# A change to a kernel

A Trainium2 kernel in raw Bass. Each change is traced through the code before it is run; then its result is given, and at the end why.

## The inputs

From the reference program:

~~~python
D_MODEL = 1024
BATCH = 1
SEQ = 512
DEPTH = 1
EPS = 1e-6
N_MOD = 6
CONV_WIDTH = D_MODEL
CONV_KERNEL = 31
MLSTM_HEADS = 4
MLSTM_HEAD_DIM = D_MODEL // MLSTM_HEADS
MLSTM_WIDTH = MLSTM_HEADS * MLSTM_HEAD_DIM
QK_CONV = 4
CHUNK = 64
D_FF = ((8 * D_MODEL + 3 * 256 - 1) // (3 * 256)) * 256
N_GLU = 2 * CONV_WIDTH
N_QK = 2 * MLSTM_WIDTH
N_V = MLSTM_WIDTH
N_O = MLSTM_WIDTH
N_IF = 2 * MLSTM_HEADS
N_MERGE = 2 * D_MODEL
N_IN = N_GLU + N_QK + N_V + N_O + N_IF + N_MERGE
IN_SPLITS = (N_GLU, N_GLU + N_QK, N_GLU + N_QK + N_V, N_GLU + N_QK + N_V + N_O,
             N_GLU + N_QK + N_V + N_O + N_IF)
F_BIAS_OFFSET = N_GLU + N_QK + N_V + N_O + MLSTM_HEADS
DEPTH_2 = 2
N_MIXERS = 3
BLOCK = 128
ROPE_THETA = 500000.0
ROPE_FRAC = 4
NEG_INF = -1e30
A_HEADS = 8
A_QK_DIM = 128
A_ROPE_DIM = A_QK_DIM // ROPE_FRAC
A_NOPE_DIM = A_QK_DIM - A_ROPE_DIM
A_V_DIM = 128
A_KV_RANK = 256
IDX_HEADS = 16
IDX_DIM = 64
TOPK_MAX = 256
B_HEADS = 16
B_KV_HEADS = 4
B_WINDOW = 128
def setup_inputs(seed=0):
    out = dict(first_inputs(seed))
    for name, value in second_inputs(seed + 1).items():
        if name != "x":
            out[name + "_2"] = value
    return out
def setup_inputs(seed=0):
    import zlib
    import numpy as np
    out = dict(_drawn_inputs(seed))
    spreads = {}
    factors = {'conv_dw_b': 5.385,
     'conv_ln_b': 8.0,
     'b_conv_pw': 5.262,
     'qk_conv_b': 8.0,
     'mlstm_norm_g': 3.018,
     'g_mem_2': 8.0,
     'g_final_2': 8.7,
     'a_kv_norm_2': 8.0,
     'b_sinks_2': 30.759,
     'f_conv_b_2': 17.639,
     'g_ffn_2': 8.0}
    for name, (base, spread) in spreads.items():
        noise = np.random.default_rng([zlib.crc32(name.encode()), seed]).standard_normal(out[name].shape)
        drawn = base * np.exp(spread * noise) if base else spread * noise
        out[name] = __import__('jax').numpy.asarray(drawn.astype(out[name].dtype))
    for name, factor in factors.items():
        out[name] = (out[name] * factor).astype(out[name].dtype)
    return out
~~~

## The kernel

This version passes the check below. Parts that the changes do not touch are left out, as marked.

~~~python
from contextlib import ExitStack
import concourse.bass as bass
import concourse.mybir as mybir
import numpy as np
F32 = mybir.dt.float32
F32R = mybir.dt.float32r
I32 = mybir.dt.int32
ACT = mybir.ActivationFunctionType
ALU = mybir.AluOpType
AX = mybir.AxisListType.X
P = 128
T = 512
TB = T // P
D = 1024
DT = D // P
HEADS = 4
KW = 31
QW = 4
FF = 2816
FT = FF // P
# ... lines 21 to 23 left out
IDX_HEADS = 16
# ... lines 25 to 27 left out
NEG = -1e30
OUTSIDE = -3.0e38
CHOSEN = -3.2e38
SLOT = DT * 2 * P
# ... lines 32 to 42 stand in the diff
    ("a_mem", 2), *ffn_stages(0), ("a_keys", 1), ("a_idx", 4), ("a_kv", 1), ("a_qmem", 1), ("a_q", 4), ("a_uk", 1), ("a_uv", 1),
    ("a_out", 8), *ffn_stages(1),
# ... lines 45 to 47 left out
PIECES = {"a_mem": 0, "b_mem": 0, "a_keys": 4, "a_uk": 2, "gates": 2, **{f"ffn{k}_up{part}": 2 for k in range(3) for part in range(len(PARTS))}}
SPLIT = {"a_uk", "a_uv", "a_out", "b_out", "glu", "qk", "a_q", "a_idx", "a_keys", "a_kv", "a_qmem", "b_q", "b_k", "b_v", "b_qmem", "gates", "v", "o", "merge_mlstm", "merge_conv", "conv_pw", "mix_out"} | {name for k in range(3) for name, _ in ffn_stages(k)}
def job_table():
    first, loaded, split, before, n, count = {}, {}, [], [], 0, [0, 0]
    for name, jobs in STAGES:
        first[name] = n
# ... lines 54 to 60 left out
FIRST, LOADED, JOB_SPLIT, SPLITS_BEFORE = job_table()
JOB_STAGE = [name for name, jobs in STAGES for _ in range(jobs)]
def slot_before(n):
    n -= 2
    while JOB_STAGE[n] in NO_SLOT:
# ... lines 66 to 72 left out
def seven_at(k, part, i):
    return k in SEVEN and (0 if part else 2) <= i < PARTS[part][1] // 2
def upper_counts():
    n, at = 1, {}
    def did(*event):
        nonlocal n
        n += 1
        at[event] = n
    for k in range(3):
        if k and k in SEVEN:
            for c in range(2):
                did(k, "tokens", c)
        for part, (_, tiles) in enumerate(PARTS):
            if seven_at(k, part, 0):
                for e in range(6):
                    did(k, part, 0, e)
            for i in range(tiles // 2):
                if i == 0 and seven_at(k, part, 0):
                    did(k, part, 0, "first")
                if seven_at(k, part, i + 1):
# ... lines 93 to 107 stand in the diff
    for k in SEVEN:
        at[k] = n
        n += 4
        for part, (_, tiles) in enumerate(PARTS):
            for i in range(-1, tiles // 2):
                if seven_at(k, part, i + 1) and (i >= 0 or part):
                    at[k, part, i + 1] = n
                    n += 4
                if seven_at(k, part, i) and k == 0:
# ... lines 117 to 126 stand in the diff
           ("g_last", 8), ("kv_g", 2), ("fconv_w", 2 * FT * 3), ("fconv_b", 2 * FT), ("sinks", B_HEADS),
           ("b_if", 1)]
# ... lines 129 to 145 left out
    for name, half, heads in (("rot32", 16, 1), ("rot64", 8, 2)):
# ... lines 147 to 195 left out
    def did(self, ins):
        ins.then_inc(self.sem, 1)
        self.n += 1
    def settle(self, but=0):
# ... lines 200 to 207 left out
def build(nc, io):
    ctx = ExitStack()
    with ctx:
# ... lines 211 to 215 left out
        xT = sb("xT", [P, DT, T])
# ... lines 217 to 230 left out
        mod = sb("mod", [P, 6 * DT])
# ... lines 232 to 285 left out
        w_split = [split_region(f"w_split{p}", 2, DT * 2 * P) for p in range(2)]
# ... lines 287 to 292 left out
        hid = [split_region("hid_hi", PARTS[0][1], T)]
# ... lines 294 to 306 left out
        token_rows = lambda x: x.rearrange("p (a n b) -> p n a b", a=2, n=2)
        tokens_of = lambda c: token_halves[c // (DT // 2)][:, :, 2 * (c % (DT // 2)):2 * (c % (DT // 2)) + 2, :]
# ... lines 309 to 321 left out
        RING = 4
# ... lines 323 to 355 left out
        banks = [ctx.enter_context(nc.psum_tensor(f"bank{i}", [P, T], F32)) for i in range(8)]
        weights_in = [sem("weights_in0"), sem("weights_in1")]
# ... lines 358 to 360 left out
        hi_ready = [sem("hi_ready0"), sem("hi_ready1")]
        lo_ready = [sem("lo_ready0"), sem("lo_ready1")]
        product_done = [sem("product_done0"), sem("product_done1")]
        bank_free = [sem("bank_free0"), sem("bank_free1")]
        act_steps, dve_steps, pool_steps = sem("act_steps"), sem("dve_steps"), sem("pool_steps")
        S = {n: sem(n) for n in (
            "start_ready mix_square0 mix_square1 rows_inverse rows_spread half_upper half_lower rows_ready "
            "mem_square mem_ready x_then_odd_rot_in ada_rows_done ada_rows_copied ada_first_done ada_begun ada_summed ada_copied ada_cols_done "
            "slot_zeroed gate_cum gate_ready cols_in cons_in consts_in pos_in half_in vbias_sums mem_in out_written pads_zero silu_c_ready modg_ready angle_then_sum_ready "
            "square_ready square_used root_ready norm_ready norm_scaled norm_hi hid_hi_ready hid_ready sig_ready qk_raw conv4_begun conv4_ready conv_begun conv_taken "
            "softplus_then_sums_upper g_turned_then_products decay_ready g_cols_ready nm_ready em_ready "
# ... lines 372 to 388 left out
        def slot(p, kc, n):
            return wslots[:, p * SLOT:p * SLOT + kc * n].rearrange("p (c n) -> p c n", n=n)
        JOBS = dict(STAGES)
        SIZE = {name: (OUT_K * P if name in ("a_out", "b_out") else DT * 2 * P) for name in SPLIT}
# ... lines 393 to 399 stand in the diff
            n0 = FIRST[name]
            assert JOBS[name] % 2 == 0
            with eng.Fori(first, JOBS[name] // 2 if end is None else end) as i:
                for u in range(2):
                    yield i, u, (n0 + u) % 2, (n0 + u) // 2 + i
# ... lines 405 to 408 left out
        def one(name, j):
            n = FIRST[name] + j
            return n % 2, n // 2
# ... lines 412 to 421 left out
        TILES_BEFORE, NORM_NO = {}, {}
        for k, (name, _, _) in enumerate(NORMS):
# ... lines 424 to 426 left out
        LATE_TILES = {name: k * DT for k, name in enumerate(("a_mix", "ffn1", "b_mix", "ffn2"))}
        LATE_NO = {name: k for k, name in enumerate(LATE_TILES)}
        AFTER_FFN = ("a_mix", "b_mix", "last")
# ... lines 430 to 433 left out
        def norm_act(act, name, src, ready=0):
# ... lines 435 to 450 left out
        def norm_split(act, name, shift=None, first=0, end=DT):
            for c in range(first, end):
                n = SPLIT_TILES_BEFORE[name] + c
                act.wait_ge(S["norm_scaled"], n + 1)
                src = banks[6 + n % 2][:]
                if shift is None:
                    ins = nc.scalar.activation(h_split[0][:, c, :], src, ACT.Copy)
                else:
                    ins = nc.scalar.activation(h_split[0][:, c, :], src, ACT.Identity, bias=shift(c))
                ins.then_inc(S["norm_hi"], 1)
        def late_gain(name, c):
            if name == "a_mix":
# ... lines 463 to 469 stand in the diff
            nc.scalar.activation(halves(h_split[0][:, j, :]), plain(down_bank(name, j)[:]), ACT.Identity,
                                 scale=late_gain(norm, j)).then_inc(S["late_hi"], 1)
        def late_squares(act, norm, name, j):
            p, use = one(name, j)
            n = LATE_TILES[norm] + j
            src = plain(down_bank(name, j)[:])
# ... lines 476 to 489 left out
        def late_dve(dve, steps, norm, name, gate=None):
# ... lines 491 to 547 left out
        def norm_dve(dve, steps, name, src, dst, gain, shift=None):
# ... lines 549 to 565 left out
        def norm_dve_split(dve, steps, name, src, gain, shift=None):
# ... lines 567 to 648 left out
        plain = lambda bank: bank.rearrange("p (b a) -> p a b", a=2)
        halves = lambda x: x.rearrange("p (a b) -> p a b", a=2)
        block = ctx.enter_context(nc.Block())
        @block.sync
        def _(sp):
# ... lines 654 to 659 left out
            def load(name, kc, width, pieces, also=None):
                n0, split = FIRST[name], name in SPLIT
                first = 0 if n0 and all(JOB_SPLIT[slot_before(n0 + u)] == split for u in range(2)) else 1
                if first:
                    for i, u, p, use in turn_of(name, 0):
                        if n0:
                            slot_free(n0 + u)
                        fetch(name, kc, width, pieces, i, u, p)
                        if also:
                            also(i, u, p)
                for i, u, p, use in pairs(sp, name, first):
                    if split:
                        sp.wait_ge(lo_ready[p], SPLITS_BEFORE[n0 + u] + i)
                    else:
                        sp.wait_ge(product_done[p], use)
                    fetch(name, kc, width, pieces, i, u, p)
                    if also:
                        also(i, u, p)
# ... lines 678 to 684 left out
            def cut(w, lo, hi, n):
                return w[:, :, lo:hi].rearrange("p c (j n) -> p c j n", n=n)
            def load_one(name, j, kc, width, pieces):
                p, use = one(name, j)
                slot_free(FIRST[name] + j)
                for lo, hi, src in pieces:
                    sp.dma_start(slot(p, kc, width)[:, :, lo:hi], src).then_inc(weights_in[p], 16)
            def load_ffn(k, w_up, w_down):
                up = w_up.rearrange("(c p) n -> p c n", p=P)
                down = w_down.rearrange("(c p) n -> p c n", p=P)
# ... lines 695 to 701 stand in the diff
                if j >= 2:
                    slot_free(FIRST["glu"] + j)
                sp.dma_start(slot(p, 1, DT * 2 * P)[:, 0, :], io["w_glu"][j]).then_inc(weights_in[p], 16)
            for half in range(2):
                sp.dma_start(xT[:, 4 * half:4 * half + 4, :].rearrange("p a b -> p (a b)"),
                             io["x"][:, 4 * T * half:4 * T * (half + 1)]).then_inc(x_first_in[half], 16)
            for c in range(DT):
                sp.dma_start(ada_first[c], io["w_ada_first"][c]).then_inc(ada_first_in[c], 16)
                if c == 0:
                    src, dst, half = first_glu
# ... lines 712 to 775 left out
        def _(pe):
# ... lines 777 to 809 left out
            def product_of(bank, w, x, start, stop):
                return nc.tensor.matmul(bank[:], w, woven(x), start=start, stop=stop)
            def split_job(p, kc, width, rhs, waits, tiles=2, split=None, between=(), late=None):
                between = list(between)
                w = [(split or w_split)[p][:, part, 0:kc * width].rearrange("p (c n) -> p c n", n=width) for part in range(2)]
                order = [(m, c) for c in range(kc) for m in range(tiles)] if waits else [(m, c) for m in range(tiles) for c in range(kc)]
                for m, c in order:
                    if waits and m == 0:
                        pe.wait_ge(S[waits[0]], waits[1] + c + 1)
                    for wp, hp in ((0, 0), (0, 1), (1, 0)):
                        last = product_of(banks[2 * p + m], w[wp][:, c, m * P:(m + 1) * P], rhs(c, hp),
                                         c == 0 and wp + hp == 0, c == kc - 1 and wp == 1)
                    if between and (m * kc + c) % 2 == 1:
                        between.pop(0)()
                    if late and (m, c) == (1, 5):
# ... lines 825 to 831 stand in the diff
                def tiles(q, first, end):
                    for c in range(first, end):
                        pe.wait_ge(S[waits[0]], waits[1] + c + 1)
                        for wp, hp in ((0, 0), (0, 1), (1, 0)):
                            last = product_of(banks[2 * p + (q != p)], w[q][wp][:, c, :], rhs(c, hp), c == 0 and wp + hp == 0, c == kc - 1 and wp == 1)
                    if end == kc:
# ... lines 838 to 851 stand in the diff
                pe.wait_ge(bank_free[q], use + 1)
                for e, bank, at, tokens in ((0, 7, 0, 2), (1, 7, 1, 0), (2, 6, 1, 1), (4, 6, 0, (0, 0)), (3, 2 * q, 1, (1, 1)), (5, 2 * q, 0, (1, 0)), (6, 2 * q + 1, 0, 3)):
                    if e < 6:
                        pe.wait_ge(S["sums_lower"], LOWER[unit] + e + 1)
                    else:
                        pe.wait_ge(lo_ready[q], SPLITS_BEFORE[FIRST[name] + 2 * i] + 1)
# ... lines 858 to 868 left out
            def up_part(k, part):
                name = f"ffn{k}_up{part}"
                for i in range(JOBS[name] // 2):
                    if i == part == 0:
                        waits = ("late_ready", LATE_TILES[f"ffn{k}"]) if k else ("norm_ready", TILES_BEFORE["ffn0"])
# ... lines 874 to 896 left out
            def start_split(name, j):
                p, use = one(name, j)
                pe.wait_ge(lo_ready[p], SPLITS_BEFORE[FIRST[name] + j] + 1)
                pe.wait_ge(bank_free[p], use + 1)
                return p
# ... lines 902 to 970 left out
                    last = nc.tensor.matmul(banks[7][:, at:at + 1], ada_sums[:, m * P:(m + 1) * P], con("one", 1), start=True, stop=True)
# ... lines 972 to 1103 left out
                        nc.tensor.matmul(banks[6][32 * q:32 * q + 32, 0:P], con("one", 32), probs_t[:, j, q * P:(q + 1) * P],
                                         start=(j == 0), stop=(j == q))
# ... lines 1106 to 1180 left out
            split_product("mix_out", DT, 2 * P, lambda c, part: mixed_split[part][:, c, :], ("mixed_lo_ready", 0))
            memory_kv("a_mem", 0, lambda: stage_mean("ffn0", 2))
# ... lines 1183 to 1189 stand in the diff
                return bank_free[p], use + 2
            def rotations(tiles, name, rows, done, source):
# ... lines 1192 to 1361 left out
                last = nc.tensor.matmul(banks[4][:, b:b + 1], rstd[0:1, b * P:(b + 1) * P], con("one", 1, 1), start=True, stop=True)
# ... lines 1363 to 1395 left out
                    nc.tensor.matmul(banks[7][:], con("one"), wslots[:, 0:T], start=True, stop=True)
# ... lines 1397 to 1412 left out
        def _(act):
# ... lines 1414 to 1416 left out
            act.sem_inc(S["hid_ready"], 2)
# ... lines 1418 to 1430 left out
            def split_job(n):
                p, size = n % 2, SIZE[JOB_STAGE[n]]
                act.wait_ge(weights_in[p], LOADED[n])
                if n >= 2:
                    act.wait_ge(product_done[p], slot_before(n) // 2 + 1)
                nc.scalar.activation(split_of(JOB_STAGE[n], p)[:, 0, 0:size], slot(p, 1, size)[:, 0, :], ACT.Copy).then_inc(hi_ready[p], 1)
            def split_first(name, u):
                split_job(FIRST[name] + u)
# ... lines 1439 to 1443 left out
            def split_ahead(name, take=None, last_first=False):
                turns = JOBS[name] // 2
                for i, u, p, use in pairs(act, name, 0, turns - 1):
                    if name in SPLIT:
                        size = SIZE[name]
                        act.wait_ge(weights_in[p], weights_of(name, u, i + 1))
                        act.wait_ge(product_done[p], use + 1)
                        nc.scalar.activation(split_of(name, p)[:, 0, 0:size], slot(p, 1, size)[:, 0, :], ACT.Copy).then_inc(hi_ready[p], 1)
                    if take:
                        take(i, u, p, use)
                for i, u, p, use in turn_of(name, turns - 1):
                    n = slot_after(FIRST[name] + 2 * i + u)
                    ahead = n is not None and JOB_SPLIT[n]
                    late = last_first and u == 1
                    if ahead and not late:
                        split_job(n)
                    if take:
                        take(i, u, p, use)
                    if ahead and late:
                        split_job(n)
            def squares(norm, tiles=1):
                nc.scalar.activation(small[:, 112 + NORM_NO[norm]:113 + NORM_NO[norm]], con("eps", 1), ACT.Sqrt)
                def take(i, u, p, use):
                    act.wait_ge(bank_free[p], use + 2)
                    for m in range(tiles):
                        n = i * (2 * tiles) + (TILES_BEFORE[norm] + u * tiles + m)
                        act.wait_ge(S["square_used"], n - 1)
                        nc.scalar.activation(square[:, (u * tiles + m) % 2, :], xT[:, i * (2 * tiles) + (u * tiles + m), :],
                                             ACT.Square).then_inc(S["square_ready"], 1)
                return take
# ... lines 1474 to 1705 left out
            def sum_uppers(k, part, i):
                for e, made in enumerate((1, 3, 4, 4)):
                    act.wait_ge(S["angle_then_sum_ready"], SUMS[k, part, i] + made)
                    nc.scalar.activation(entries[k][e][0][:], entry_sums[k][e], ACT.Copy).then_inc(S["softplus_then_sums_upper"], 1)
            def block_uppers(k, part, i):
                n = FIRST[f"ffn{k}_up{part}"] + 2 * i
                act.wait_ge(weights_in[n % 2], LOADED[n])
                act.wait_ge(product_done[n % 2], slot_before(n) // 2 + 1)
                for e, block in ((4, (0, 0)), (5, (0, 1)), (6, (1, 1))):
                    nc.scalar.activation(entries[k][e][0][:], block_of(k, *block), ACT.Copy).then_inc(S["softplus_then_sums_upper"] if e < 6 else hi_ready[n % 2], 1)
            def first_product(k, part, i):
# ... lines 1717 to 1730 stand in the diff
                    def conv_or_gate(t, p, use):
                        n = FT * k + t0 + t
                        act.wait_ge(product_done[p], use + 1)
                        if k:
                            act.wait_ge(S["gates_scaled"], n - FT + 1)
                            nc.scalar.activation(up_acc[:, p, :], banks[4 + p][:], ACT.Identity, bias=b3[:, t, :],
                                                 scale=w3[:, t, 2:3]).then_inc(S["conv3_in"], 1)
# ... lines 1738 to 1741 left out
                    def gate_and_upper(t, p, first=None):
# ... lines 1743 to 1749 left out
                        nc.scalar.activation(hid[0][:, t, :], banks[2 * p][:], ACT.Copy).then_inc(S["hid_hi_ready"], 1)
                    for i in range(tiles // 2):
                        following = (k, part, i + 1) if seven_at(k, part, i + 1) else None
                        p, use = one(name, 2 * i)
                        if i == 0 and seven_at(k, part, 0):
                            first_product(k, part, 0)
                        if following:
                            sum_uppers(*following)
# ... lines 1758 to 1768 stand in the diff
                            act.wait_ge(weights_in[p], LOADED[ahead])
                            act.wait_ge(product_done[p], use + 1)
                            first, second = slice(0, SLOT // 2), slice(SLOT // 2, SLOT)
                            raw = slot(p, 1, SLOT)[:, 0, :]
                            nc.scalar.activation(w_split[p][:, 0, first], raw[:, first], ACT.Copy).then_inc(S["softplus_then_sums_upper"], 1)
                            conv_or_gate(2 * i + 1, p, use)
                            nc.scalar.activation(w_split[p][:, 0, second], raw[:, second], ACT.Copy).then_inc(hi_ready[p], 1)
                        else:
# ... lines 1777 to 1787 stand in the diff
                                block_uppers(k, part + 1, 0)
# ... lines 1789 to 1795 stand in the diff
                        nc.scalar.activation(xT[:, c, :], xT[:, c, :], ACT.Copy, scale=col("g_last", c)).then_inc(S["mixed_ready"], 1)
                    act.wait_ge(S["rows_spread"], SPREADS + 2)
                    nc.scalar.activation(square[:, 0, :], banks[6][:], ACT.Copy).then_inc(S["rows_ready"], 1)
                    for c in range(LAST_POOL):
# ... lines 1800 to 1812 stand in the diff
                        split_job(n)
                    late_squares(act, norm, name, j)
# ... lines 1815 to 1837 left out
            def take_tiles(dst):
                def take(i, u, p, use):
                    act.wait_ge(product_done[p], use + 1)
                    for m in range(2):
                        last = nc.scalar.activation(halves(dst[:, 4 * i + 2 * u + m, :]), plain(banks[2 * p + m][:]), ACT.Copy)
                    last.then_inc(bank_free[p], 1)
# ... lines 1844 to 1944 left out
            other = one("a_uv", 0)[0]
# ... lines 1946 to 1957 left out
            for n in range(2 * TB):
                b, half = divmod(n, 2)
# ... lines 1960 to 1963 left out
                nc.scalar.activation(halves(v_heads[:, b, half * T:(half + 1) * T]), plain(banks[6 + n % 2][:]),
# ... lines 1965 to 1970 stand in the diff
            memory_v("b_mem", 1)
# ... lines 1972 to 1995 left out
            for b in range(TB):
                last = nc.scalar.activation(halves(v_groups[:, b, :]), plain(banks[2 * p + b // 2][:, (b % 2) * 2 * P:(b % 2 + 1) * 2 * P]), ACT.Copy,
                                            scale=small[:, 104 + b:105 + b])
            last.then_inc(bank_free[p], 1)
            act.wait_ge(S["rope_ready"], 28)
            for head in (0, 64):
                for half in (0, 64):
# ... lines 2003 to 2008 stand in the diff
        def _(dve):
# ... lines 2010 to 2255 left out
                nc.vector.tensor_scalar(trig[:, k, :], turns, PI_IN, -PI_IN, ALU.min, ALU.max).then_inc(S["angle_then_sum_ready"], 1)
# ... lines 2257 to 2335 left out
            def token_sums_made(k):
                def sum_of(j, a, b):
                    nc.vector.tensor_tensor(token_plain[j], token_plain[a], token_plain[b], ALU.subtract).then_inc(S["angle_then_sum_ready"], 1)
                def made(n):
                    dve.wait_ge(S["angle_then_sum_ready"], SUMS[k] + n)
                ready = lambda n: (S["softplus_then_sums_upper"], UPPER[k, "tokens", n]) if k else (S["sums_lower"], n + 1)
                dve.wait_ge(*ready(0))
                sum_of(0, 2, 0)
                dve.wait_ge(*ready(1))
                made(1)
                sum_of(2, 1, 2)
                made(2)
                sum_of(1, 1, 0)
                made(3)
                sum_of(3, 3, 1)
            def sum_of_blocks(k, e, a, b, op):
                nc.vector.tensor_tensor(entry_sums[k][e], a, b, op).then_inc(S["angle_then_sum_ready"], 1)
# ... lines 2353 to 2389 left out
            def up_part(k, part, turn):
                name, tiles = f"ffn{k}_up{part}", PARTS[part][1]
                for i in range(tiles // 2):
                    following = (k, part, i + 1) if seven_at(k, part, i + 1) else None
                    unit = seven_at(k, part, i)
# ... lines 2395 to 2404 left out
                    if unit:
                        late_sums(k, part, i)
                    turn(2 * i, None)
# ... lines 2408 to 2427 stand in the diff
            for part, (t0, tiles) in enumerate(PARTS):
                up_part(0, part, lambda t, between: hidden(t0 + t, t, one(f"ffn0_up{part}", t)[0], between))
                if part < LAST:
# ... lines 2431 to 2527 left out
            def attend(k, early=None):
# ... lines 2529 to 2542 left out
                        ins = nc.vector.tensor_tensor_reduce(out=out, in0=src, in1=mask, scale=-grp["scale"], scalar=-NEG, op0=op, op1=ALU.min,
                                                             accum_out=stat(n, e))
# ... lines 2545 to 2568 left out
                for g in range(len(groups) + SUM_LAG + 1):
# ... lines 2570 to 2577 left out
                    if early and g in early:
                        early[g]()
# ... lines 2580 to 2587 stand in the diff
                        p, use = one(f"ffn{k}_up{part}", t)
                        n = FT * k + t0 + t
                        dve.wait_ge(product_done[p], use + 1)
                        nc.vector.tensor_tensor(halves(banks[4 + p][:]), plain(banks[2 * p][:]), halves(rstd[:]), ALU.mult).then_inc(S["gates_scaled"], 1)
                        nc.vector.tensor_tensor(in_pairs(banks[2 * p + 1][:]), in_pairs(banks[2 * p + 1][:]), woven(rstd[:]), ALU.mult).then_inc(S["ups_scaled"], 1)
                        dve.wait_ge(S["conv3_in"], n - FT + 1)
                        dve.wait_ge(S["gates_scaled"], n - FT + 1)
# ... lines 2595 to 2634 left out
                steps.settle()
                steps.did(nc.vector.tensor_scalar(left, left, CHOSEN, NEG, ALU.not_equal, ALU.mult))
# ... lines 2637 to 2642 stand in the diff
            turned_tables(2, 18)
            nc.vector.tensor_scalar(banks[5][:], trig[:, 3, :], con("sign64", 1), None, ALU.mult).then_inc(S["q_tables"], 1)
            dve.wait_ge(S["q_tables"], 5)
            for k, t in enumerate((*range(8), *KEYS)):
# ... lines 2647 to 2649 left out
                dve.wait_ge(S["rot_sin_ready"], n + 1)
                dve.wait_ge(S["rot_cos_ready"], 8 + k + 1)
# ... lines 2652 to 2657 stand in the diff
            nc.vector.reciprocal(rstd[:, 0:P], rstd[:, 0:P]).then_inc(S["rows_inverse"], 1)
            wait_emptied(dve, f"ffn2_down{LAST}")
            dve.wait_ge(S["rows_spread"], SPREADS + 1)
            for c in range(LAST_POOL, DT):
                nc.vector.scalar_tensor_tensor(out=xT[:, c, :], in0=xT[:, c, :], scalar=col("g_last", c), in1=banks[5][:],
                                               op0=ALU.mult, op1=ALU.mult).then_inc(S["norm_ready"], 1)
        @block.gpsimd
        def _(pool):
            steps = Steps(pool, pool_steps)
            def lower_weights(name, p, before, pieces=1):
                size, part = SIZE[name], split_of(name, p)
# ... lines 2669 to 2674 left out
            def split_weights(*names, first=0):
                for name in names:
                    if first == "turn":
                        for i, u, p, use in turn_of(name, 0):
                            lower_weights(name, p, SPLITS_BEFORE[FIRST[name] + u])
                    elif JOBS[name] > 2:
                        for i, u, p, use in pairs(pool, name, first):
                            lower_weights(name, p, SPLITS_BEFORE[FIRST[name] + u] + i)
                    else:
                        for n in range(FIRST[name], FIRST[name] + JOBS[name]):
                            lower_weights(name, n % 2, SPLITS_BEFORE[n])
            def entry_lowers(k, part, i):
                n = FIRST[f"ffn{k}_up{part}"] + 2 * i
                for e, block in enumerate((None, None, None, None, (0, 0), (0, 1), (1, 1))):
                    hi, lo = entries[k][e]
                    if e < 6:
                        pool.wait_ge(S["softplus_then_sums_upper"], UPPER[k, part, i, e])
                    else:
                        pool.wait_ge(hi_ready[n % 2], SPLITS_BEFORE[n] + 1)
                    nc.gpsimd.tensor_tensor(lo[:], block_of(k, *block) if block else entry_sums[k][e], hi[:].bitcast(F32),
                                            ALU.subtract).then_inc(S["sums_lower"] if e < 6 else lo_ready[n % 2], 1)
# ... lines 2696 to 2701 stand in the diff
                raw = slot(p, 1, SLOT)[:, 0, :]
                pool.wait_ge(S["softplus_then_sums_upper"], UPPER[k, part, i, "half"])
                nc.gpsimd.tensor_tensor(w_split[p][:, 1, 0:half], raw[:, 0:half], w_split[p][:, 0, 0:half].bitcast(F32), ALU.subtract)
# ... lines 2705 to 2712 stand in the diff
                        last.then_inc(S["sums_lower"], 1)
            def ffn(k):
                for part, (_, tiles) in enumerate(PARTS):
                    for i in range(tiles // 2):
                        if seven_at(k, part, i):
# ... lines 2718 to 2725 stand in the diff
                        if i:
                            lower_in_halves(k, part, i)
# ... lines 2728 to 2738 stand in the diff
            def lower_halves(name, j, nth):
                p, size = one(name, j)[0], SIZE[name]
                pool.wait_ge(S["half_upper"], nth)
                half = size // 2
                raw = slot(p, 1, size)[:, 0, :]
                nc.gpsimd.tensor_tensor(w_split[p][:, 1, 0:half], raw[:, 0:half], w_split[p][:, 0, 0:half].bitcast(F32),
                                        ALU.subtract).then_inc(S["half_lower"], 1)
                pool.wait_ge(hi_ready[p], SPLITS_BEFORE[FIRST[name] + j] + 1)
# ... lines 2747 to 2757 left out
            size = DT * 2 * P
# ... lines 2759 to 2899 left out
    tiles = lambda v: v.reshape(-1, P).T
# ... lines 2901 to 2938 left out
~~~

## The check

Each version is built for the chip and then run in the instruction-level simulator with its race detector on. The run must end, and the outputs must be finite and agree with the reference within bounds. A version can fail by a data race, a semaphore race, a deadlock, NaN or inf, wrong values, a read of memory that it has not written, or a refusal by the build. The simulator fills memory that was never written with NaN and refuses most reads of bytes that still belong to an earlier tile.

## Change 1, to the kernel above

~~~diff
--- before.py
+++ after.py
@@ -32,11 +32,12 @@
 OUT_K = 10
 LAST_POOL = 2
 SPREADS = 5 + HEADS
-PARTS = ((0, 8), (8, 8), (16, FT - 16))
+PARTS = ((0, 8), (8, 6), (14, FT - 14))
 LAST = len(PARTS) - 1
+DOWN = [P if part == LAST else 2 * P for part in range(len(PARTS))]
 SEVEN = (0, 1, 2)
 def ffn_stages(k):
-    return [(f"ffn{k}_{what}{part}", jobs) for part, (_, n) in enumerate(PARTS) for what, jobs in (("up", n), ("down", DT))]
+    return [(f"ffn{k}_{what}{part}", jobs) for part, (_, n) in enumerate(PARTS) for what, jobs in (("up", n), ("down", DT if part == LAST else DT // 2))]
 STAGES = [
     ("glu", 8), ("qk", 8), ("gates", 1), ("v", 4), ("o", 4),
     ("merge_mlstm", 4), ("merge_conv", 4), ("conv_pw", 4), ("mix_out", 4),
@@ -93,15 +94,26 @@
                     for e in range(6):
                         did(k, part, i + 1, e)
                 if i == part == 0 and k in SEVEN:
-                    did(k, "token_sum", 2)
-                    did(k, "token_sum", 0)
+                    for j in (2, 0, 1, 3):
+                        did(k, "token_sum", j)
                 if i + 1 < tiles // 2:
                     did(k, part, i + 1, "half")
                 if seven_at(k, part, i + 1):
                     did(k, part, i + 1, "first")
-                if i == part == 0 and k in SEVEN:
-                    did(k, "token_sum", 1)
-                    did(k, "token_sum", 3)
+        did(k, "down_half")
+    return at
+def lower_counts():
+    n, at = 0, {}
+    for k in range(3):
+        if k in SEVEN:
+            n += 4 if k else 6
+            for part, (_, tiles) in enumerate(PARTS):
+                for i in range(tiles // 2):
+                    if seven_at(k, part, i):
+                        at[k, part, i] = n
+                        n += 6
+        n += 1
+        at[k, "down_half"] = n
     return at
 def sum_counts():
     n, at = 4, {}
@@ -117,10 +129,9 @@
                     n += 1
                     at[k, part, i, "late"] = n
     return at
-UPPER, SUMS = upper_counts(), sum_counts()
+UPPER, SUMS, LOWER = upper_counts(), sum_counts(), lower_counts()
 UNITS = [(k, part, i) for k in SEVEN for part in range(len(PARTS)) for i in range(PARTS[part][1] // 2) if seven_at(k, part, i)]
 PRODUCTS = {unit: 1 + 2 * n for n, unit in enumerate(UNITS)}
-LOWER = {unit: 2 * (0 in SEVEN) + 4 * (SEVEN.index(unit[0]) + 1) + 6 * n for n, unit in enumerate(UNITS)}
 COLUMNS = [("b_ada", 48), ("c", 8), ("norm_mix_g", 8), ("b_glu", 16), ("b_qk", 16), ("b_o", 8), ("b_merge", 16),
            ("dw_w", DT * KW), ("dw_b", 8), ("ln_g", 8), ("ln_b", 8), ("b_pw", 8), ("qk_w", 16 * QW), ("qk_b", 16),
            ("mlstm_g", 8), ("norm_ffn_g", 8), ("spare", 24), ("final_g", 8), ("g_mix", 16), ("g_ffn", 16), ("g_mem", 8),
@@ -393,7 +404,7 @@
         SIZE["gates"] = DT * P
         SIZE["a_uk"] = SIZE["a_uv"] = 2 * D
         SIZE |= {f"ffn{k}_{what}{part}": n for k in range(3) for part, (_, tiles) in enumerate(PARTS)
-                for what, n in (("up", DT * 2 * P), ("down", tiles * P))}
+                for what, n in (("up", DT * 2 * P), ("down", tiles * P if part == LAST else tiles * 2 * P))}
         def block_of(k, m, half):
             return slot(FF_PARITY[k], DT, 2 * P)[:, DT // 2 * half:DT // 2 * (half + 1), m * P:(m + 1) * P]
         def pairs(eng, name, first=0, end=None):
@@ -463,7 +474,7 @@
                 return modg[:, 0, c:c + 1]
             return col("g_mix", DT + c) if name == "b_mix" else col("g_ffn", c + (DT if name == "ffn2" else 0))
         def down_bank(name, j):
-            return banks[2 * one(name, 0)[0] + 1] if name[:3] == "ffn" and j == 1 else banks[2 * one(name, j)[0]]
+            return banks[2 * one(name, 0)[0] + 1] if j == 1 and name in [f"ffn{k}_down{LAST}" for k in range(3)] else banks[2 * one(name, j)[0]]
         def late_upper(act, norm, name, j):
             n = LATE_TILES[norm] + j
             act.wait_ge(S["resid_ready"], n + 1)
@@ -695,7 +706,7 @@
                 for part, (t0, n) in enumerate(PARTS):
                     lo, hi = t0 * P, (t0 + n) * P
                     load(f"ffn{k}_up{part}", DT, 2 * P, [(0, P, cut(up, lo, hi, P)), (P, 2 * P, cut(up, FF + lo, FF + hi, P))])
-                    load(f"ffn{k}_down{part}", n, P, [(0, P, cut(down[:, t0:t0 + n, :], 0, D, P))])
+                    load(f"ffn{k}_down{part}", n, DOWN[part], [(0, DOWN[part], cut(down[:, t0:t0 + n, :], 0, D, DOWN[part]))])
             first_glu = io["w_glu"][0], slot(0, 1, DT * 2 * P)[:, 0, :], DT * P
             def load_glu(j):
                 p, use = one("glu", j)
@@ -825,7 +836,7 @@
                         late_mean(late)
                 assert not between
                 last.then_inc(product_done[p], 1)
-            def first_downs(name, kc, rhs, waits):
+            def last_downs(k, name, kc, rhs, waits):
                 p, _ = one(name, 0)
                 other, _ = one(name, 1)
                 w = {q: [w_split[q][:, part, 0:kc * P].rearrange("p (c n) -> p c n", n=P) for part in range(2)] for q in (p, other)}
@@ -838,14 +849,25 @@
                         last.then_inc(product_done[q], 1)
                 start_split(name, 0)
                 tiles(p, 0, kc - 1)
+                if k == 0:
+                    tiles(p, kc - 1, kc)
                 pe.wait_ge(lo_ready[other], SPLITS_BEFORE[FIRST[name] + 1] + 1)
-                tiles(other, 0, kc - 1)
-                tiles(p, kc - 1, kc)
-                tiles(other, kc - 1, kc)
-                for i, u, q, use in pairs(pe, name, 1):
-                    pe.wait_ge(lo_ready[q], SPLITS_BEFORE[FIRST[name] + u] + i + 1)
-                    pe.wait_ge(bank_free[q], use + 1)
-                    split_job(q, kc, P, rhs, None, 1)
+                tiles(other, 0, kc - 3)
+                if k:
+                    tiles(p, kc - 1, kc)
+                tiles(other, kc - 3, kc)
+                _, use = one(name, 2)
+                pe.wait_ge(bank_free[p], use + 1)
+                for c in range(kc):
+                    if c == 0:
+                        pe.wait_ge(S["sums_lower"], LOWER[k, "down_half"])
+                    if c == kc // 2:
+                        pe.wait_ge(lo_ready[p], SPLITS_BEFORE[FIRST[name] + 2] + 1)
+                    for wp, hp in ((0, 0), (0, 1), (1, 0)):
+                        last = product_of(banks[2 * p], w[p][wp][:, c, :], rhs(c, hp), c == 0 and wp + hp == 0, c == kc - 1 and wp == 1)
+                last.then_inc(product_done[p], 1)
+                for j in range(3, JOBS[name]):
+                    split_job(start_split(name, j), kc, P, rhs, None, 1)
             def seven_products(k, part, i):
                 name, unit = f"ffn{k}_up{part}", (k, part, i)
                 q, use = one(name, 2 * i)
@@ -1183,7 +1205,12 @@
             def ffn(k):
                 for part, (t0, n) in enumerate(PARTS):
                     up_part(k, part)
-                    first_downs(f"ffn{k}_down{part}", n, lambda c, half: hid[half][:, c, :], ("hid_ready", 2 + FT * k + t0))
+                    name, rhs, waits = f"ffn{k}_down{part}", lambda c, half: hid[half][:, c, :], ("hid_ready", 2 + FT * k + t0)
+                    if part == LAST:
+                        last_downs(k, name, n, rhs, waits)
+                        continue
+                    for j in range(JOBS[name]):
+                        split_job(start_split(name, j), n, 2 * P, rhs, waits if j == 0 else None)
             ffn(0)
             def emptied(name, j):
                 p, use = one(name, j)
@@ -1717,14 +1744,22 @@
                 act.wait_ge(S["g_turned_then_products"], PRODUCTS[k, part, i] + 1)
                 nc.scalar.activation(up_gate[:, 1 - FF_PARITY[k], 0:HALF], banks[6][:, 0:HALF], ACT.Copy).then_inc(S["softplus_then_sums_upper"], 1)
             def token_upper(k, j):
-                act.wait_ge(S["angle_then_sum_ready"], SUMS[k] + 4)
+                act.wait_ge(S["angle_then_sum_ready"], SUMS[k] + (3 if j in (2, 0) else 4))
                 nc.scalar.activation(token_sums[j][0][:], token_plain[j], ACT.Copy).then_inc(S["softplus_then_sums_upper"], 1)
+            def whole_tokens(k):
+                for c in range(DT):
+                    act.wait_ge(S["late_x"], LATE_TILES[f"ffn{k}"] + c + 1)
+                    last = nc.scalar.activation(tokens_of(c), token_rows(xT[:, c, :]), ACT.Copy, scale=late_gain(f"ffn{k}", c))
+                    if c % 4 == 3:
+                        last.then_inc(S["softplus_then_sums_upper"], 1)
+            def split_down_in_halves(k):
+                n = FIRST[f"ffn{k}_down{LAST}"] + 2
+                p, size = n % 2, SIZE[JOB_STAGE[n]]
+                act.wait_ge(weights_in[p], LOADED[n])
+                act.wait_ge(product_done[p], n // 2)
+                for half, done in ((slice(0, size // 2), S["softplus_then_sums_upper"]), (slice(size // 2, size), hi_ready[p])):
+                    nc.scalar.activation(w_split[p][:, 0, half], slot(p, 1, size)[:, 0, half], ACT.Copy).then_inc(done, 1)
             def ffn(k):
-                if k and k in SEVEN:
-                    for c in range(DT):
-                        last = nc.scalar.activation(tokens_of(c), token_rows(xT[:, c, :]), ACT.Copy, scale=late_gain(f"ffn{k}", c))
-                        if c % 4 == 3:
-                            last.then_inc(S["softplus_then_sums_upper"], 1)
                 for part, (t0, tiles) in enumerate(PARTS):
                     name, down = f"ffn{k}_up{part}", f"ffn{k}_down{part}"
                     w3, b3 = conv3_of(max(k, 1), t0, tiles)
@@ -1758,11 +1793,16 @@
                             block_uppers(*following)
                         else:
                             split_job(slot_after(FIRST[name] + 2 * i))
+                        first_pair = i == part == 0 and k in SEVEN
+                        if first_pair and k:
+                            token_upper(k, 2)
                         conv_or_gate(2 * i, p, use)
+                        if first_pair and k:
+                            token_upper(k, 0)
                         gate_and_upper(2 * i, p)
-                        if i == part == 0 and k in SEVEN:
-                            token_upper(k, 2)
-                            token_upper(k, 0)
+                        if first_pair:
+                            for j in (1, 3) if k else (2, 0, 1, 3):
+                                token_upper(k, j)
                         p, use = one(name, 2 * i + 1)
                         ahead = slot_after(FIRST[name] + 2 * i + 1)
                         if i + 1 < tiles // 2:
@@ -1777,11 +1817,8 @@
                             split_job(ahead)
                             conv_or_gate(2 * i + 1, p, use)
                         gate_and_upper(2 * i + 1, p, following)
-                        if i == part == 0 and k in SEVEN:
-                            token_upper(k, 1)
-                            token_upper(k, 3)
                     if part < LAST:
-                        for j in range(DT):
+                        for j in range(JOBS[down]):
                             n = slot_after(FIRST[down] + j)
                             if seven_at(k, part + 1, 0) and n == FIRST[f"ffn{k}_up{part + 1}"]:
                                 sum_uppers(k, part + 1, 0)
@@ -1789,7 +1826,13 @@
                             else:
                                 split_job(n)
                 if k == 2:
-                    split_ahead(f"ffn2_down{LAST}", squares("last"), True)
+                    take = squares("last")
+                    for j in range(DT):
+                        if j == 0:
+                            split_down_in_halves(2)
+                        elif j + 2 < DT:
+                            split_job(FIRST[down] + j + 2)
+                        take(j // 2, j % 2, *one(down, j))
                     act.wait_ge(S["square_used"], TILES_BEFORE["last"] + DT)
                     nc.scalar.activation(rstd[:, 0:P], banks[4][:, 0:P], ACT.Sqrt, bias=con("eps", 1)).then_inc(S["root_ready"], 1)
                     for c in range(LAST_POOL):
@@ -1800,13 +1843,15 @@
                         act.wait_ge(S["pool_tiles"], DT + TB - 1 + c + 1)
                         act.dma_start(io["out"].rearrange("(c p) t -> p c t", p=P)[:, c, :], xT[:, c, :]).then_inc(S["out_written"], 16)
                 else:
-                    late_stage(f"ffn{k}_down{LAST}", AFTER_FFN[k])
-            def late_stage(name, norm):
+                    late_stage(f"ffn{k}_down{LAST}", AFTER_FFN[k], lambda: split_down_in_halves(k))
+            def late_stage(name, norm, split_first=None):
                 for j in range(DT):
                     n = slot_after(FIRST[name] + j)
                     if j == 0:
                         nc.scalar.activation(small[:, 118 + LATE_NO[norm]:119 + LATE_NO[norm]], con("eps", 1), ACT.Sqrt)
-                    if j < DT - 1:
+                    if j == 0 and split_first:
+                        split_first()
+                    elif j < DT - 1:
                         split_job(n)
                     late_upper(act, norm, name, j)
                     if j == DT - 1:
@@ -1965,6 +2010,8 @@
                                      ACT.Copy).then_inc(S["v_taken"] if n < 2 * TB - 1 else bank_free[p], 1)
             attend(0, "a_out")
             late_stage("a_out", "ffn1")
+            if 1 in SEVEN:
+                whole_tokens(1)
             late_root_act(act, "ffn1")
             ffn(1)
             memory_k("b_mem", 1)
@@ -2003,6 +2050,8 @@
                     act.dma_start(kw_heads[half:half + 64, head // 64:4:2, :], key_tiles[head:head + 64, :, :]).then_inc(S["dup_ready"], 16)
             attend(2, "b_out")
             late_stage("b_out", "ffn2")
+            if 2 in SEVEN:
+                whole_tokens(2)
             late_root_act(act, "ffn2")
             ffn(2)
         @block.vector
@@ -2408,20 +2457,22 @@
                     turn(2 * i + 1, (lambda: early_sums(*following)) if following else None)
             def down_sums(k, part, gate=None):
                 name = f"ffn{k}_down{part}"
-                for j in range(DT):
+                for j in range(JOBS[name]):
                     p, use = one(name, j)
                     dve.wait_ge(product_done[p], use + 1)
-                    src = plain(down_bank(name, j)[:])
-                    if gate is None:
-                        ins = nc.vector.tensor_tensor(halves(xT[:, j, :]), halves(xT[:, j, :]), src, ALU.add)
-                    else:
-                        ins = nc.vector.scalar_tensor_tensor(out=halves(xT[:, j, :]), in0=src, scalar=mod[:, gate * DT + j:gate * DT + j + 1], in1=halves(xT[:, j, :]),
-                                                             op0=ALU.mult, op1=ALU.add)
+                    for m in range(2):
+                        t = 2 * j + m
+                        src = plain(banks[2 * p + m][:])
+                        if gate is None:
+                            ins = nc.vector.tensor_tensor(halves(xT[:, t, :]), halves(xT[:, t, :]), src, ALU.add)
+                        else:
+                            ins = nc.vector.scalar_tensor_tensor(out=halves(xT[:, t, :]), in0=src, scalar=mod[:, gate * DT + t:gate * DT + t + 1], in1=halves(xT[:, t, :]),
+                                                                 op0=ALU.mult, op1=ALU.add)
                     ins.then_inc(bank_free[p], 1)
                     if seven_at(k, part + 1, 0):
-                        if j == DT - 3:
+                        if j == JOBS[name] - 3:
                             three_sums(k, part + 1, 0)
-                        if j == DT - 2:
+                        if j == JOBS[name] - 2:
                             fourth_sum(k, part + 1, 0)
             if 0 in SEVEN:
                 token_sums_made(0)
@@ -2580,8 +2631,6 @@
                     if g > SUM_LAG and (g - SUM_LAG) % TB == 0:
                         lower(g - SUM_LAG - 1)
             def ffn(k):
-                if k in SEVEN:
-                    token_sums_made(k)
                 for part, (t0, tiles) in enumerate(PARTS):
                     w3, _ = conv3_of(k, t0, tiles)
                     def turn(t, between):
@@ -2637,6 +2686,8 @@
             steps.settle()
             attend(0)
             late_dve(dve, steps, "ffn1", "a_out")
+            if 1 in SEVEN:
+                token_sums_made(1)
             late_root_dve(dve, steps, "ffn1")
             ffn(1)
             late_root_dve(dve, steps, "b_mix")
@@ -2652,6 +2703,8 @@
                 nc.vector.tensor_tensor(tile(t), turned, rot_cos[:, n % 2, :], ALU.add).then_inc(S["rope_ready"], 1)
             attend(2, {LAG: lambda: scaled_job("b_qmem", 0, [(q_mem[:, m, :], m, P) for m in range(2)])})
             late_dve(dve, steps, "ffn2", "b_out")
+            if 2 in SEVEN:
+                token_sums_made(2)
             late_root_dve(dve, steps, "ffn2")
             ffn(2)
             dve.wait_ge(S["root_ready"], NORM_NO["last"] + 1)
@@ -2696,6 +2749,14 @@
             def token_lower(k, j):
                 pool.wait_ge(S["softplus_then_sums_upper"], UPPER[k, "token_sum", j])
                 nc.gpsimd.tensor_tensor(token_sums[j][1][:], token_plain[j], token_sums[j][0][:].bitcast(F32), ALU.subtract).then_inc(S["sums_lower"], 1)
+            def lower_down_in_halves(k):
+                n = FIRST[f"ffn{k}_down{LAST}"] + 2
+                p, size = n % 2, SIZE[JOB_STAGE[n]]
+                for half, ready, done in ((slice(0, size // 2), (S["softplus_then_sums_upper"], UPPER[k, "down_half"]), S["sums_lower"]),
+                                          (slice(size // 2, size), (hi_ready[p], SPLITS_BEFORE[n] + 1), lo_ready[p])):
+                    pool.wait_ge(*ready)
+                    nc.gpsimd.tensor_tensor(w_split[p][:, 1, half], slot(p, 1, size)[:, 0, half], w_split[p][:, 0, half].bitcast(F32),
+                                            ALU.subtract).then_inc(done, 1)
             def lower_in_halves(k, part, i):
                 n = FIRST[f"ffn{k}_up{part}"] + 2 * i + 1
                 p, half = n % 2, SLOT // 2
@@ -2705,8 +2766,8 @@
                 pool.wait_ge(hi_ready[p], SPLITS_BEFORE[n] + 1)
                 nc.gpsimd.tensor_tensor(w_split[p][:, 1, half:], raw[:, half:], w_split[p][:, 0, half:].bitcast(F32),
                                         ALU.subtract).then_inc(lo_ready[p], 1)
-            def whole_tokens(first, end):
-                for c in range(first, end):
+            def whole_tokens():
+                for c in range(DT):
                     pool.wait_ge(S["norm_ready"], TILES_BEFORE["ffn0"] + c + 1)
                     last = nc.gpsimd.tensor_tensor(tokens_of(c), token_rows(h_split[0][:, c, :].bitcast(F32)), token_rows(h_split[1][:, c, :].bitcast(F32)), ALU.add)
                     if c % 4 == 3:
@@ -2718,8 +2779,6 @@
                             entry_lowers(k, part, i)
                         else:
                             lower_job(f"ffn{k}_up{part}", 2 * i)
-                        if k == part == 0 and i == 1 and k in SEVEN:
-                            whole_tokens(4, DT)
                         if part == 0 and i == 1 and k in SEVEN:
                             token_lower(k, 2)
                             token_lower(k, 0)
@@ -2728,11 +2787,19 @@
                         else:
                             lower_job(f"ffn{k}_up{part}", 1)
                             if k == part == 0 and k in SEVEN:
-                                whole_tokens(0, 4)
+                                whole_tokens()
                         if part == 0 and i == 1 and k in SEVEN:
                             token_lower(k, 1)
                             token_lower(k, 3)
-                    split_weights(f"ffn{k}_down{part}")
+                    down = f"ffn{k}_down{part}"
+                    if part < LAST:
+                        split_weights(down)
+                        continue
+                    for j in range(JOBS[down]):
+                        if j == 2:
+                            lower_down_in_halves(k)
+                        else:
+                            lower_job(down, j)
             def lower_job(name, j, pieces=1):
                 n = FIRST[name] + j
                 lower_weights(name, n % 2, SPLITS_BEFORE[n], pieces)
~~~

### Trace

1. Hunks in order.
 - PARTS becomes (0,8),(8,6),(14,8). DOWN gives width 256 for parts 0 and 1, 128 for the last. Down jobs become 4, 4, 8.
 - `upper_counts` moves token_sum 1 and 3 ahead of "half" and adds "down_half". `lower_counts` replaces the LOWER formula.
 - SIZE, `down_bank` and `load_ffn` follow the widths.
 - PE: `last_downs` for the last part, with job 2 taken in halves; `split_job` with two tiles for the other parts.
 - ACT: `token_upper`, `whole_tokens`, `split_down_in_halves`, the ffn loop, the k == 2 tail, `late_stage`.
 - DVE: `down_sums` takes two banks per job; `token_sums_made` moves before `late_root_dve`.
 - Pool: `lower_down_in_halves`, `whole_tokens` in one go, the down loop.

2. Sizes and parity. Jobs per ffn are 8+4+6+4+8+8 = 38, all even, so each stage starts on the same parity. A down job holds 8*256 = 2048 columns (part 0), 6*256 = 1536 (part 1) or 8*128 = 1024 (last). SLOT is 8*2*128 = 2048 and `w_split` is `DT * 2 * P` = 2048, so nothing overflows. `hid` has `PARTS[0][1]` = 8 tiles, and the last part needs 8. The load view `slot(p, n, 256)` is flat of size n*256, as ACT's `slot(p, 1, size)` reads it and as PE's view with n=width takes it apart.

3. Could entries or sums occupy the half that 1024-column downs used to leave free? `sum_uppers` for unit (k,0,2) runs at i=1 with no `product_done` wait, while up jobs 2 and 3 fill both `w_split` regions with 2048 columns. Entries 0 and 1 therefore cannot lie there in the passing code. Entries 4 to 6 wait `product_done[n % 2]` for the preceding slot user, here down job 2. The wider down hits neither.

4. PE, parts 0 and 1. `split_job(start_split(name, j), n, 2 * P, rhs, waits if j == 0 else None)` fills banks 2p and 2p+1. Job 0 waits `hid_ready` per c; the later jobs follow in order. `start_split` waits `bank_free[p]`, which already guarded both banks for up jobs. Each bank has one start, at c == 0, so the two groups do not share a zero region.

5. DVE `down_sums`: job 0 adds banks 2p, 2p+1 into xT 0 and 1; job 3 into 6 and 7. Columns j*256 are tiles 2j and 2j+1, so the indices and `mod` columns agree. The single `bank_free` increment sits on the second add. Does this loop ever run on the 8-job last part, giving t = 15? The old body evaluated `seven_at(k, part + 1, 0)`, and `PARTS[3]` would have raised, so the last part never came here.

6. Sums at `JOBS[name] - 3` = 1 and `- 2` = 2. Three_sums at j=1 needs up job 0 in the slot, whose load waits for the lower of down job 2. ACT splits job 2 at j=0 after job 0's product, Pool lowers it, SP loads. DVE released job 1's bank before stopping, so PE proceeds. ACT at j=2 reaches `sum_uppers`, needing the fourth sum after job 2 is drained; jobs 2 and 3 were split at j=0 and j=1. No cycle.

7. Hid reuse: part 1 writes `hid[0]` after `product_done` of its up job. The Trainium skill's TensorE page says matmuls start and complete in program order, so that count also covers all downs of part 0.

8. Upper counts against ACT. For i=0, part 0: tokens 2,0,1,3, then half, then first. The code does 2, 0 and 1, 3 around the first gate for k>0, and all four after it for k=0, all before the odd job's half. Same order. "down_half" follows the last pair: `late_stage` calls `split_first()` at j=0, and the k=2 tail at j=0. The next k's `whole_tokens` comes later and is counted next. Agreed.

9. Lower counts. k=0: 2 whole-token increments plus 4 token lowers = 6; the units in order i=2,3 / 0,1,2 / 0..3 make 9*6 = 54; so down_half = 61. k=1 starts at 61+4 = 65. Pool does its whole tokens at i=0, token lowers at i=1, and down j == 2 after every unit. Agreed.

10. `last_downs`, k=0: p runs c 0..7, then other 0..4 and 5..7. k=1: p 0..6, other 0..4, p 7, other 5..7. Banks 2p and 2p+1 each get one start and one stop, and `product_done` rises for p, then other. Job 2 waits `bank_free[p]` at use+1, meaning tile 0 is drained. Then c=0 waits sums_lower and c=4 waits `lo_ready[p]`. The half is 512 columns, c 0..3; the boundary matches. Jobs 3..7 go through `start_split`.

11. `split_down_in_halves` waits `product_done[p]` at n//2, which equals `slot_before(n) // 2 + 1` with slot_before = n-2, the last part's job 0. hi_ready and lo_ready still rise once per job, so `SPLITS_BEFORE` holds. SP reloads the slot after lo_ready, from Pool's second half; each core finishes its first half before its second.

12. The k=2 tail: j=0 splits job 2, j=1 splits 3, up to j=5 splitting 7, each before `take`. The old split_ahead had the same order. `take(j // 2, j % 2, p, use)` yields tile j with plain integers.

13. Token sums: `token_upper` for 2 and 0 waits +3. The sums are made in order 0, 2, 1, 3; the third reads 1 and 0 and writes 1, so 2 and 0 are final by then. Operands are legal.

14. `whole_tokens(k)` now runs before `late_root_act`. It waits `S["late_x"]` per tile; the line that increments late_x is in left-out code, as is its entry in S. ACT has already passed `late_squares` for tile 7, which depends on every out-projection product, so attention readers are finished. DVE's `token_sums_made` follows `late_dve` and waits for ACT's counts, and ACT needs only `late_dve`. No cycle. xT is next written by `down_sums`, behind those sums on DVE.

15. Pool at k=0 fills tokens 4..7 one pair earlier, after `norm_ready` for each tile. Where token_halves lies is left out. DVE waits sums_lower 1 and 2, and Pool needs only the splits of jobs 0 and 1, made before ffn. No hang.

16. Weighing: counts, banks and sizes close. The riskiest new access is ACT's early read of xT in `whole_tokens`, closed by `act.wait_ge(S["late_x"], LATE_TILES[f"ffn{k}"] + c + 1)` as far as printed. What remains is aliasing of the token regions and unseen constants tied to eight down jobs. A pass is forecast; a race would be the next candidate.

Verdict before the run: it passes the check (chance of passing: 75 in 100).

### Result

The version passed the check. It also gave the right result on a Trainium2 chip.

## Why change 1 passed

A near version failed with a data race:

~~~text
RaceCondition: Single-core race (core 0)
READ(xT) without proper synchronization with prior op WRITE(xT) which is Activation instruction #774, but this READ is only synchronized with Activation instructions through #771.
Prior Instruction I-14402 : ACT Activation out=[dt.float32@xT_set+3584:[[4096, 128], [1, 512]]] in=[dt.float32@bank2_set:[[512, 128], [1, 2], [2, 256]], 0, 1, 0] func=ActivationFunctionType.Copy  update:S[late_x]++1
[cut]
~~~

From that version to this one:

~~~diff
--- before.py
+++ after.py
@@ -1749,4 +1749,5 @@
             def whole_tokens(k):
                 for c in range(DT):
+                    act.wait_ge(S["late_x"], LATE_TILES[f"ffn{k}"] + c + 1)
                     last = nc.scalar.activation(tokens_of(c), token_rows(xT[:, c, :]), ACT.Copy, scale=late_gain(f"ffn{k}", c))
                     if c % 4 == 3:
~~~

The easiest place to break was `whole_tokens`. Change 1 moves this read of `xT` ahead of `late_root_act`, straight after `late_stage`, whose ACT instructions have only just written those tiles.

The near version lacks only `act.wait_ge(S["late_x"], LATE_TILES[f"ffn{k}"] + c + 1)`. Its message names an ACT Activation #774 that writes `xT_set+3584` and increments `late_x`. 3584 is 7*512, so this is tile 7. The later READ(xT) is synchronized only through ACT #771. The reader is likely the c = 7 trip of the loop; the message does not name it, nor say whether k was 1 or 2.

The rule comes from the message and the one-line repair: a place later in ACT's queue does not order a read after an earlier write's completion. The Trainium skill's VectorE page also reports a stale ScalarE accumulator output used as the next op's `scale`. With the wait, trip c reads only after the count for tile c.

In the passing kernel the same loop stood at the head of `ffn(k)`, after `late_root_act`. Waits in that left-out body likely protected it. The near version on a chip: not run.

The trace in hindsight. The forecast was right. Step 14 decided it and step 16 ranked it: the early ACT read of `xT`, closed by the `late_x` wait. The result settles the doubt about the increment in left-out code: the message shows an ACT write of `xT` with `update:S[late_x]++1`.

Step 8 is false in "then half, then first" for i=0 of part 0: `seven_at(k, 0, 1)` needs 2 <= 1, so no "first" is counted there. Recounted and right: 38 jobs, 54 entry lowers, 61, 65.

Step 14's "so attention readers are finished" rested on partly left-out bodies, and step 15 on the unseen place of `token_halves`. The pass supports both, and clears step 16's doubt about constants tied to eight down jobs.

To carry over. When a ScalarE read is moved up to just behind ScalarE writes of the same tiles, check that a wait or an explicit drain covers those writes, up to the last tile, because queue order alone did not satisfy the race check here.
